# A change to a kernel

A Trainium2 kernel in raw Bass. Each change is traced through the code before it is run; then its result is given, and at the end why.

## The inputs

From the reference program:

~~~python
D_MODEL = 1024
BATCH = 1
SEQ = 512
DEPTH = 2
CHUNK = 64
CONV_W = 4
BR_W = 512
N_BRANCH = 3
DN_HEADS = 4
DN_DK = 128
DN_DV = 128
LRU_W = BR_W
LRU_BLOCKS = 8
LRU_BLK = LRU_W // LRU_BLOCKS
LRU_C = 8.0
LA_HEADS = 8
LA_HD = 64
LA_PAST = 8
LA_BAND = (LA_PAST + 1) * CHUNK
REL_CLIP = 128
MEM_LEN = 256
XA_HEADS = 4
XA_HD = D_MODEL // XA_HEADS
D_FF = 2816
ALPHA = (2 * DEPTH) ** 0.25
BETA = (8 * DEPTH) ** -0.25
LN_EPS = 1e-5
NORM_EPS = 1e-6
NEG_INF = -1e30
SPLITS = (DN_HEADS * DN_DK, DN_HEADS * DN_DK, DN_HEADS * DN_DV, DN_HEADS * DN_DV,
          DN_HEADS, DN_HEADS, LRU_W, LRU_W, LA_HEADS * LA_HD, LA_HEADS * LA_HD,
          LA_HEADS * LA_HD, N_BRANCH * D_MODEL)
N_IN = sum(SPLITS)
kernel_name = "hybrid_deltanet_rglru_chunkattn_deepnorm"
~~~

The reference program's inputs, by name, type and shape:

~~~text
x: float32 [1, 512, 1024]
mem: float32 [1, 256, 1024]
ln_g: float32 [2, 4, 1024]
ln_b: float32 [2, 4, 1024]
ffn_w12: float32 [2, 2, 1024, 5632]
ffn_w3: float32 [2, 2, 2816, 1024]
mix_w_in: float32 [2, 1024, 7688]
dn_conv_w: float32 [2, 4, 1536]
dn_a_log: float32 [2, 4]
dn_dt_bias: float32 [2, 4]
dn_norm_w: float32 [2, 128]
lru_conv_w: float32 [2, 4, 512]
lru_conv_b: float32 [2, 512]
lru_gate_w: float32 [2, 2, 8, 64, 64]
lru_gate_b: float32 [2, 2, 512]
lru_lambda: float32 [2, 512]
la_rel_bias: float32 [2, 8, 257]
w_branch: float32 [2, 3, 512, 1024]
mix_w_out: float32 [2, 1024, 1024]
xa_wq: float32 [2, 1024, 1024]
xa_wkv: float32 [2, 1024, 2048]
xa_wo: float32 [2, 1024, 1024]
~~~

## The kernel

This version passes the check below. Parts that the changes do not touch are left out, as marked.

~~~python
from contextlib import ExitStack
import numpy as np
import concourse.bass as bass
from concourse import mybir
F32 = mybir.dt.float32
F32R = mybir.dt.float32r
ALU = mybir.AluOpType
ACT = mybir.ActivationFunctionType
AX = mybir.AxisListType
P = 128
DEPTH = 2
SEQ = 512
# ... lines 13 to 17 left out
KB = BRW // P
NBR = 3
HA = 8
HDA = 64
# ... lines 22 to 46 left out
    def add(kind, a, b, at=0, ends=True):
# ... lines 48 to 96 left out
    at = DN_PE.index((h, step))
# ... lines 98 to 133 left out
def tokens(half):
    return slice(0, SEQ) if half is None else slice(half * HALF, (half + 1) * HALF)
# ... lines 136 to 156 left out
        self.sem, self.per_layer, self.start = handle, per_layer, start
# ... lines 158 to 161 left out
        self.sem, self.steps, self.next, self.start = handle, steps, 0, start
# ... lines 163 to 174 left out
        self.eng, self.sem, self.n = eng, handle, 0
# ... lines 176 to 228 left out
CORE = {x for h in range(HN) for x in pe_core(h, lambda s: []) + pe_tail(h, [])}
LRU_BESIDE_DVE = ({4 * p + 5 + n: ("conv", p, n) for p in range(KB) for n in range(4)}
                  | {4 * p + 21 + n: ("g_arg", p, n) for p in range(KB) for n in range(2)}
                  | {4 * p + 24: ("g_gate", p, 0) for p in range(KB)})
LRU_BESIDE_ACT = {4 * p + 4: ("x", p) for p in range(KB)} | {4 * p + 20: ("g_sq", p) for p in range(KB)} | {
    4 * p + 23: ("g_th", p) for p in range(KB)}
LRU_BESIDE_END = 4 * (KB - 1) + 25
LRU_ACT = [(f"{x}{p}",) for p in range(KB) for x in ("g_sq", "g_th")]
LRU_ACT += [(f"{x}{p}",) for p in range(KB) for x in ("r", "i", "a", "s", "sq")]
LRU_ACT += [(f"q{p}",) for p in range(KB)] + [(f"y_hi{p}",) for p in range(KB)]
LRU_DVE = [(f"conv{p}",) for p in range(KB)] + [(f"{x}{p}",) for p in range(KB) for x in ("g_arg", "g_gate")]
LRU_DVE += [(f"{x}{p}",) for p in range(KB) for x in ("q", "xi")]
LRU_DVE += [(x,) for p in range(KB) for x in ([f"h{p}", f"y{p}"] + ([f"y_lo{p - 1}"] if p else []))] + [(f"y_lo{KB - 1}",)]
def trunk(nc, xT, memT, stream, par_d, ba_w_d, gate_w_d, table_d, const_d, ext_d, outT):
    with ExitStack() as ctx:
        def sem(name):
            return ctx.enter_context(nc.semaphore(name))
        def sb(name, shape, dt=F32, scope=ctx):
            return scope.enter_context(nc.sbuf_tensor(name, shape, dt))
        xf = sb("xf", [P, KD, SEQ])
        xh = sb("xh", [P, KD, SEQ], F32R)
        xl = sb("xl", [P, KD, SEQ], F32R)
        raw = sb("raw", [P, SLOTS, UNIT])
        wh = sb("wh", [P, SLOTS, UNIT], F32R)
# ... lines 253 to 259 stand in the diff
        ones = sb("ones", [P, P])
        mean_w = sb("mean_w", [P, P])
        eps_rms = sb("eps_rms", [P, 1])
        eps_l2 = sb("eps_l2", [P, 1])
        eps_0 = sb("eps_0", [P, 1])
        stat = sb("stat", [P, 5, CH])
        rooted = sb("rooted", [P, 1])
        rms_w = sb("rms_w", [P, 1])
        with ExitStack() as ffn:
# ... lines 269 to 274 stand in the diff
            ycl = sb("ycl", [P, 2 * KB, SEQ], F32R, mix)
            rows = sb("rows", [P, SEQ], F32, mix)
            cols = sb("cols", [P, 3, CH, HN], F32, mix)
            hc2 = [sb(f"hc{n}", [P, 2, CH], F32, mix) for n in range(2)]
            rates = sb("rates", [P, 3, CH], F32, mix)
            sb("mix_fill", [P, 8], F32, mix)
            lam = sb("lam", [P, 8, KB], F32, mix)
            nea = sb("nea", [32, 2], F32, mix)
            with ExitStack() as att:
                aq = sb("aq", [P, KB, SEQ], F32, att)
                ak = sb("ak", [P, KB, SEQ], F32, att)
                av = sb("av", [P, CH, BRW], F32, att)
                bias = sb("bias", [P, HA, 2 * P], F32, att)
                ext = sb("ext", [HA, 3 * P - 1], F32, att)
                sc = sb("sc", [P, CH, SEQ], F32, att)
                pt = sb("pt", [P, CH, SEQ], F32, att)
                neg_max = sb("neg_max", [P, HA * CH], F32, att)
                row_sum = sb("row_sum", [P, HA * CH], F32, att)
                inv_sum = sb("inv_sum", [P, HA * CH], F32, att)
                lc = sb("lc", [P, KB, SEQ], F32, att)
            gt = sb("gt", [P, 2, SEQ], F32, mix)
            with ExitStack() as lru:
                lr = sb("lr", [P, KB, SEQ], F32, lru)
                li = sb("li", [P, KB, SEQ], F32, lru)
            with ExitStack() as dn:
                yah = sb("yah", [P, KB, SEQ], F32R, dn)
                yal = sb("yal", [P, KB, SEQ], F32R, dn)
                with ExitStack() as heads:
# ... lines 303 to 314 left out
                with ExitStack() as mrg:
                    mh = sb("mh", [P, KD, SEQ], F32R, mrg)
                    ml = sb("ml", [P, KD, SEQ], F32R, mrg)
        with ExitStack() as xa:
            mraw = sb("mraw", [P, KD, MEM], F32, xa)
            meh = sb("meh", [P, KD, MEM], F32R, xa)
            mel = sb("mel", [P, KD, MEM], F32R, xa)
            xk = sb("xk", [P, KD, MEM], F32, xa)
            xq = sb("xq", [P, KD, SEQ], F32, xa)
            oh = sb("oh", [P, KD, SEQ], F32R, xa)
            ol = sb("ol", [P, KD, SEQ], F32R, xa)
            x_negmax = sb("x_negmax", [P, HX * CH], F32, xa)
            x_sum = sb("x_sum", [P, HX * CH], F32, xa)
            x_inv = sb("x_inv", [P, HX * CH], F32, xa)
        xv = mraw[:, :, :].rearrange("p k m -> p (k m)").rearrange("p (a f) -> p a f", a=KM)
        lx, lg = xf[:, 0:KB, :], xf[:, KB:2 * KB, :]
        ba_w = sc[:, 0, :].rearrange("p (k m) -> p k m", k=KD)
        row_f = pt[0:HN, 0, :]
        tt = tmp[3].rearrange("p (c m) -> p c m", c=CH)
        ident = const[:, C_ID:C_ID + P]
        flip = const[:, C_FLIP:C_FLIP + P]
        causal = const[:, C_CAUSAL:C_CAUSAL + P]
        def level_mask(s):
            m = const[:, C_LEVEL + s * P:C_LEVEL + (s + 1) * P]
            return m.rearrange("p (a b) -> p a b", a=1).broadcast_to([P, CH, P])
        x_loaded = [sem(f"x_loaded{n}") for n in range(2)]
        const_loaded, par_loaded = sem("const_loaded"), sem("par_loaded")
        mix_par_loaded = [sem(f"mix_par_loaded{n}") for n in range(3)]
        ext_stored, bias_loaded, mem_loaded, out_stored = sem("ext_stored"), sem("bias_loaded"), sem("mem_loaded"), sem("out_stored")
        unit_loaded = [sem(f"unit_loaded{s}") for s in range(SLOTS)]
# ... lines 345 to 350 stand in the diff
        silu_th = Signal(sem("silu_th"), 2 * KF)
        inner_hi = Signal(sem("inner_hi"), 2 * KF)
        inner_lo = Signal(sem("inner_lo"), 2 * KF)
        y_sq, y_added = StepSignal(sem("y_sq"), LN_TILES), StepSignal(sem("y_added"), LN_ADDS)
        sq_added = StepSignal(sem("sq_added"), LN_SQ_ADDS)
        ahead_ready, ahead_evicted = (StepSignal(sem(n), LN_AHEAD) for n in ("ahead_ready", "ahead_evicted"))
        means_ready, sums_ready, variance, deviation = (
            StepSignal(sem(n), LN_STATS) for n in ("means_ready", "sums_ready", "variance", "deviation"))
        rate_ready, rate_spread = (StepSignal(sem(n), LN_RATES) for n in ("rate_ready", "rate_spread"))
        x_whole = Signal(sem("x_whole"), KD)
        centred, affine = (StepSignal(sem(n), LN_ROWS) for n in ("centred", "affine"))
        x_hi, x_lo = (StepSignal(sem(n), LN_ROWS, start=2 * KD) for n in ("x_hi", "x_lo"))
        ext_padded = Signal(sem("ext_padded"), 1)
        bias_flipped, bias_copied, bias_copied_late = (
            Signal(sem(n), c) for n, c in (("bias_flipped", 4), ("bias_copied", 2), ("bias_copied_late", 2)))
        bias_masked = Signal(sem("bias_masked"), 1)
        scores = Signal(sem("scores"), HA * CH)
        biased, row_max = Signal(sem("biased"), HA * CH), Signal(sem("row_max"), HA * CH)
        exps, probs = Signal(sem("exps"), HA * CH), Signal(sem("probs"), HA * CH)
        turned, turned_out = Signal(sem("turned"), HA * CH), Signal(sem("turned_out"), HA * CH)
        att_out = Signal(sem("att_out"), HA, start=1)
        yc_hi, yc_lo = Signal(sem("yc_hi"), KB), Signal(sem("yc_lo"), KB)
        lru_act, lru_dve = StepSignal(sem("lru_act"), LRU_ACT), StepSignal(sem("lru_dve"), LRU_DVE)
        lru_gates = Signal(sem("lru_gates"), 2 * KB)
# ... lines 375 to 387 left out
        acc = ctx.enter_context(nc.psum_tensor("acc", [P, 4, SEQ], F32))
        aux = ctx.enter_context(nc.psum_tensor("aux", [P, 4, SEQ], F32))
        B4, B5, B6, B7 = (aux[:, n, :] for n in range(4))
        def half_bank(norm, d, half):
            if half != 1:
                return acc[:, d % 4, :]
            return aux[:, 1, :] if d == KD - 1 else acc[:, SPLIT[norm].index(d), :]
        def spread_bank(half, x):
            return aux[:, x if half == 1 else 2 + x, :]
# ... lines 397 to 405 left out
        block = ctx.enter_context(nc.Block())
        @block.sync
        def _(sp):
            x_rows = xT.rearrange("(k p) t -> p k t", p=P)
            for s in range(SLOTS):
                sp.dma_start(raw[:, s, :], stream[s]).then_inc(unit_loaded[s], 16)
                if 1 <= s < 3:
                    sp.dma_start(xf[:, :, tokens(s - 1)], x_rows[:, :, tokens(s - 1)]).then_inc(x_loaded[s - 1], 16)
            with sp.Fori(1, ROUNDS) as i:
                for s in range(SLOTS):
                    sp.wait_ge(unit_split, i * SLOTS + (s - SLOTS + 1))
                    sp.dma_start(raw[:, s, :], stream[i * SLOTS + s]).then_inc(unit_loaded[s], 16)
            out_rows = outT.rearrange("(k p) t -> p k t", p=P)
            for half in range(2):
                for d in range(KD):
                    sp.wait_ge(affine.sem, affine.after(DEPTH - 1, 3, half, d))
                    sp.dma_start(out_rows[:, d, tokens(half)], xf[:, d, tokens(half)]).then_inc(out_stored, 16)
            sp.wait_ge(out_stored, 2 * KD * 16)
        @block.gpsimd
        def _(pool):
            pool.dma_start(const[:, :], const_d).then_inc(const_loaded, 16)
            pool.memset(ones[:, :], 1.0).then_inc(consts_set, 1)
            pool.memset(mean_w[:, :], 1.0 / DM).then_inc(consts_set, 1)
            pool.memset(eps_rms[:, :], NORM_EPS).then_inc(consts_set, 1)
# ... lines 430 to 435 stand in the diff
                pool.tensor_scalar(wh[:, s, :], raw[:, s, :], 1.0, 0.0, ALU.mult, ALU.add).then_inc(hi_step, 1)
                pool.wait_ge(hi_step, i * SLOTS + (s + 1 - by_act))
                low(s)
            def rounds(first, last, by_act):
                with pool.Fori(first, last) as i:
                    for s in range(SLOTS):
                        pool.wait_ge(unit_loaded[s], i * 16 + 16)
                        wait_apart(pool, unit_begun, i * SLOTS + (s - SLOTS + 2))
                        split(i, s, by_act)
            for s in range(SLOTS):
                pool.wait_ge(unit_loaded[s], 16)
                split(0, s, 0)
            for l in range(DEPTH):
                keys = l * LAYER_ROUNDS + UNIT0["mem_k"] // SLOTS
                rounds(max(l * LAYER_ROUNDS, 1), keys, l * KD)
                for n in range(KD):
                    wait_apart(pool, hi_by_act, l * KD + n + 1)
                    low(n % SLOTS)
                rounds(keys + KD // SLOTS, (l + 1) * LAYER_ROUNDS, (l + 1) * KD)
        @block.tensor
        def _(pe):
            def mm(out, w, x, start=True, stop=True):
                return pe.matmul(out, w, x, start=start, stop=stop, skip_group_check=True)
            def three(out, w_hi, w_lo, x_hi_, x_lo_, start, stop, begins=False, low_ready=None):
                first = mm(out, w_hi, x_hi_, start, False)
                if begins:
                    first.then_inc(unit_begun, 1)
                mm(out, w_lo, x_hi_, False, False)
                if low_ready is not None:
                    low_ready()
                return mm(out, w_hi, x_lo_, False, stop)
            def unit_here(layer, u):
                pe.wait_ge(unit_split, layer * UNITS + (u + 1))
            def unit(out, s, k_tiles, at, rhs, start, stop, ready=None, begins=True):
                for n, k in enumerate(k_tiles):
                    low_ready = None if ready is None else ready(k)
                    c = slice((at + n) * P, (at + n + 1) * P)
# ... lines 473 to 482 left out
            def free_bank(l, name, t):
                sig, base = (freed_d, FREE_D[name]) if OWNER[name] == "d" else (freed_a, FREE_A[name])
                pe.wait_ge(sig.sem, sig.at(l, base) + t)
            def simple_tile(l, name, n, ready=None, cols=slice(0, SEQ), rhs=of_x, i=0):
# ... lines 487 to 496 left out
            def first_pairs(l, name, half, ready, groups, behind, begins=True):
                low_ready, low_waited = {}, set()
                for at, group in enumerate(groups + [[]]):
                    for n, k in group:
# ... lines 501 to 504 left out
                        c = slice(k * P, (k + 1) * P)
                        first = mm(acc[:, n, tokens(half)], wh[:, n, c], xh[:, k, tokens(half)], k == 0, False)
                        if begins and k == 0 and n == 0 and half != 1:
                            first.then_inc(unit_begun, 1)
                        mm(acc[:, n, tokens(half)], wl[:, n, c], xh[:, k, tokens(half)], False, False)
                    for n, k in groups[at - 1] if at else []:
# ... lines 511 to 513 left out
                        mm(acc[:, n, tokens(half)], wh[:, n, k * P:(k + 1) * P], xl[:, k, tokens(half)], False, k == KD - 1)
# ... lines 515 to 548 left out
            def half_sums(l, norm, half):
                pe.wait_ge(sq_added.sem, sq_added.after(l, *tile_before(norm, KD - 1, half)))
                for n, c in enumerate(chunks(half)):
                    mm(aux[:, 0, n:n + 1], sq_sum[:, c * P:(c + 1) * P], mean_w[:, 0:1], n == 0, False)
                pe.wait_ge(y_added.sem, y_added.after(l, norm, KD - 1, half))
                for n, c in enumerate(chunks(half)):
                    last = mm(aux[:, 0, 2 + n:3 + n], y_sum[:, c * P:(c + 1) * P], mean_w[:, 0:1], False, True)
                means_ready.done(last, norm, half)
                pe.wait_ge(y_sq.sem, y_sq.after(l, norm, KD - 1, half))
                for n, c in enumerate(chunks(half)):
                    last = mm(aux[:, 0, n:n + 1], tmp[3][:, c * P:(c + 1) * P], mean_w[:, 0:1], False, True)
                sums_ready.done(last, norm, half)
            def half_spread(l, norm, half):
                for x in range(2):
                    pe.wait_ge(rate_ready.sem, rate_ready.after(l, norm, half, x))
                    for c in chunks(half):
                        last = mm(spread_bank(half, x)[:, c * P:(c + 1) * P], stat[:, 3 + x, c:c + 1].broadcast_to([P, P]), ident)
                    rate_spread.done(last, norm, half, x)
            def split_tiles(l, name, norm, pieces):
                tiles_ = SPLIT[norm]
                for half in range(2):
                    steps = [(d, u, k, at, ready) for d in tiles_ for u, k, at, ready in pieces(d)]
                    for n, (d, u, k, at, ready) in enumerate(steps):
# ... lines 572 to 580 left out
                        c = slice(at * P, (at + 1) * P)
# ... lines 582 to 628 left out
            def attention(l):
# ... lines 630 to 633 left out
                for n in range(4):
                    unit_here(l, UNIT0["att_v"] + n)
                    for t in range(CH):
                        if n == 0:
                            free_bank(l, "att_v", t - 3)
                        for m in range(2):
                            k, c = 2 * n + m, slice(m * BRW, (m + 1) * BRW)
                            tok = slice(t * P, (t + 1) * P)
                            o = acc[:, t, :]
                            first = mm(o, xh[:, k, tok], wh[:, n, c], k == 0, False)
                            if t == 0 and m == 0:
                                first.then_inc(unit_begun, 1)
                            mm(o, xh[:, k, tok], wl[:, n, c], False, False)
                            last = mm(o, xl[:, k, tok], wh[:, n, c], False, k == KD - 1)
                        if n == 3:
                            last.then_inc(acc_ready.sem, 1)
                pe.wait_ge(rows_ready.sem, rows_ready.at(l, 1))
                for c in range(CH):
                    last = pe.transpose(tiles(B6)[:, c, :], rows[:, c * P:(c + 1) * P], ident)
                last.then_inc(rows_turned.sem, 1)
                pe.wait_ge(cols_ready.sem, cols_ready.at(l, 1))
                pe.wait_ge(freed_a.sem, freed_a.at(l, FREE_A["att_v"] + CH))
                pe.wait_ge(bias_loaded, l * 16 + 16)
                for m in range(4):
                    mm(aux[:, m, :], flip, bias[:, 2 * m:2 * m + 2, :]).then_inc(bias_flipped.sem, 1)
# ... lines 659 to 669 stand in the diff
                    if n < 2:
                        pe.wait_ge(bias_copied_late.sem, bias_copied_late.at(l, n + 1))
                    if n >= 2:
                        pe.wait_ge(turned_out.sem, turned_out.at(l, n - 1))
                    for j in range(i + 1):
                        last = pe.transpose(aux[:, 2 + n % 2, j * P:(j + 1) * P], sc[:, i, j * P:(j + 1) * P], ident)
                    last.then_inc(turned.sem, 1)
                def values(h):
                    bank = acc[HDA * (h % 2):HDA * (h % 2) + HDA, (h // 2) % 2, :]
                    pe.wait_ge(turned_out.sem, turned_out.at(l, CH * (h + 1)))
                    if h % 2 == 0 and h >= 4:
                        pe.wait_ge(yc_lo.sem, yc_lo.at(l, h // 2 - 1))
                    for j in range(CH):
                        last = mm(bank[:, j * P:SEQ], av[:, j, h * HDA:(h + 1) * HDA], pt[:, j, j * P:SEQ],
                                  j == 0, j == CH - 1)
                    last.then_inc(att_out.sem, 1)
                def lru_part(n):
                    j, part = divmod(n, CH)
                    o = acc[:, 2 + j % 2, :]
                    if part == 0:
                        unit_here(l, UNIT0["lru_x"] + j)
                        if j >= 2:
                            pe.wait_ge(freed_a.sem, freed_a.at(l, FREE_A["lru_x"] + j - 1))
                    k = part * (KD // CH)
                    last = unit(o, j % SLOTS, range(k, k + KD // CH), k, of_x, part == 0, part == CH - 1,
                                begins=part == 0)
                    if part == CH - 1:
# ... lines 697 to 712 left out
            def rg_lru(l):
                pe.wait_ge(lru_dve.sem, lru_dve.after(l, f"conv{KB - 1}"))
                pe.wait_ge(mix_par_loaded[0], l * 16 + 16)
                for p in range(KB):
                    if p >= 2:
                        pe.wait_ge(lru_dve.sem, lru_dve.after(l, f"xi{p - 2}"))
                    for g in range(2):
                        mm(aux[:, 2 * (p % 2) + g, :], gate_w[:, g, p, :], lc[:, p, :]).then_inc(lru_gates.sem, 1)
# ... lines 721 to 726 left out
            def ba_product(l):
                pe.wait_ge(mix_par_loaded[1], l * 16 + 16)
                for k in range(KD):
                    last = mm(B7[0:64, :], ba_w[:, k, :], xf[:, k, :], k == 0, k == KD - 1)
                last.then_inc(ba_ready.sem, 1)
            mixer = [(t, part) for t in range(len(MIXER)) for part in range(PARTS[t])]
            mixer_at = [0]
            def fill(l, parts, branch_a=False):
                for _ in range(parts):
                    if mixer_at[0] == len(mixer):
                        return
                    t, part = mixer[mixer_at[0]]
# ... lines 739 to 742 left out
                    if part == 0:
# ... lines 744 to 747 left out
                        else:
                            pe.wait_ge(freed_a.sem, freed_a.at(l, FREE_A["mixer"] + MIXER_A[t - 4]))
# ... lines 750 to 752 left out
                    if (kind, a, b, part) == ("up", 1, 0, 0):
                        pe.wait_ge(lru_dve.sem, lru_dve.after(l, "y_lo3"))
                    at += part * PART
                    k = (KB * a if kind == "up" else 0) + part * PART
                    last = unit(o, u % SLOTS, range(k, k + PART), at, of_y if kind == "up" else of_x, part == 0,
                                part == PARTS[t] - 1, begins=at == 0)
                    if part == PARTS[t] - 1:
                        last.then_inc(acc_ready.sem, 1)
            def delta(l):
# ... lines 762 to 768 left out
                def spread(n, x, step):
                    filled(n, step)
                    for c in range(CH):
                        last = mm(tiles(B5)[:, c, :], rates[:, x, c:c + 1].broadcast_to([P, P]), ident)
                    done(last, n, step)
                def columns(x, of):
                    for c in range(CH):
                        last = mm(B5[:, x * CH + c:x * CH + c + 1], of[:, c * P:(c + 1) * P], rms_w[:, :] if x == 2 else ones[:, 0:1])
# ... lines 777 to 780 left out
                def beside(s, n, p):
                    if s == 1 and n < HN:
                        if n:
                            dve(n - 1, "qk")
                        done(mm(B5, ident[0:HN, n:n + 1].broadcast_to([HN, P]), rows[0:HN, :]), n, "decay_rows")
# ... lines 786 to 808 left out
                def keys_by_keys(n):
# ... lines 810 to 813 left out
                    for c in range(CH):
                        tok = slice(c * P, (c + 1) * P)
                        last = mm(tiles(B4)[:, c, :], k[:, tok], k[:, tok])
# ... lines 817 to 827 left out
                for h in range(HN):
# ... lines 829 to 840 left out
                    for c in range(CH):
                        tok = slice(c * P, (c + 1) * P)
                        last = mm(tiles(B5)[:, c, :], dc[:, 1, tok], dc[:, 0, tok])
# ... lines 844 to 851 left out
                    for s in range(1, LEVELS):
# ... lines 853 to 863 left out
                        for c in range(CH):
                            last = mm(tiles(B4)[:, c, :], tiles(tmp[1])[:, c, :], tiles(tmp[0])[:, c, :])
# ... lines 866 to 873 left out
                        if s < LEVELS - 1:
                            for c in range(CH):
                                last = mm(tiles(B7)[:, c, :], tt[:, c, :], tiles(tmp[2])[:, c, :])
                            done(last, h, f"q{s}")
                        for c in range(CH):
                            last = mm(tiles(B6)[:, c, :], tiles(tmp[2])[:, c, :], tt[:, c, :])
# ... lines 880 to 882 left out
                    for c in range(CH):
                        last = mm(tiles(B4)[:, c, :], kg[:, c, :], tt[:, c, :])
# ... lines 885 to 888 left out
                    for c in range(CH):
# ... lines 890 to 895 left out
                        last = mm(o, tt[:, c, :], vk[:, c, :], True, c == 0)
                        if c:
                            last = mm(o, tiles(tmp[2])[:, c, :], state[:, :], False, True)
# ... lines 899 to 906 left out
                        if c:
                            mm(o, state[:, :], dc[:, 0, c * P:(c + 1) * P], True, False)
                        done(mm(o, vn[:, :], qk[:, c, :], c == 0, True), h, f"o{c}")
                        if c < CH - 1:
                            done(mm(B7[:, 0:P], kd[:, c, :], vn[:, :]), h, f"s{c}")
                        if c == 1 and h + 1 < HN:
                            keys_turned(h + 1)
            def delta_end(l):
                fill(l, parts_before(HN - 1, "rms_cols"))
                pe.wait_ge(dn_act.sem, dn_act.after(l, HN - 1, "o_sq"))
                for c in range(CH):
                    last = mm(B5[:, 2 * CH + c:2 * CH + c + 1], lr[:, HN - 1, c * P:(c + 1) * P], rms_w[:, :])
# ... lines 919 to 921 left out
                for c in range(CH):
                    last = mm(tiles(B5)[:, c, :], rates[:, 2, c:c + 1].broadcast_to([P, P]), ident)
# ... lines 924 to 942 left out
            def memory_keys(l):
                pe.wait_ge(mem_lo.sem, mem_lo.at(l, 1))
                for n in range(KD):
                    simple_tile(l, "mem_k", n, cols=slice(0, MEM), rhs=lambda k: (meh[:, k, :], mel[:, k, :]))
            def memory_values(l, k):
                unit_here(l, UNIT0["mem_v"] + k)
                for t in range(4):
                    if k == 0:
                        free_bank(l, "mem_v", t - 3)
                    tok = slice((t // 2) * P, (t // 2 + 1) * P)
                    c = slice((t % 2) * SEQ, (t % 2 + 1) * SEQ)
                    s = k % SLOTS
                    first = mm(acc[:, t, :], meh[:, k, tok], wh[:, s, c], k == 0, False)
                    if t == 0:
                        first.then_inc(unit_begun, 1)
                    mm(acc[:, t, :], meh[:, k, tok], wl[:, s, c], False, False)
                    last = mm(acc[:, t, :], mel[:, k, tok], wh[:, s, c], False, k == KD - 1)
                    if k == KD - 1:
                        last.then_inc(acc_ready.sem, 1)
            def query_part(l, n, part):
                if part == 0:
                    before = FREE_A["mem_v"] + n + 1 if n < 2 else FREE_A["x_qb"] + n - 1
                    pe.wait_ge(freed_a.sem, freed_a.at(l, before))
                    unit_here(l, UNIT0["x_qb"] + n)
                k = part * (KD // X_PARTS)
                last = unit(acc[:, n % 2, :], n % SLOTS, range(k, k + KD // X_PARTS), k, of_x, part == 0,
                            part == X_PARTS - 1, begins=part == 0)
                if part == X_PARTS - 1:
# ... lines 971 to 975 left out
            def out_ahead(l, n, head):
                if head == 0:
                    pe.wait_ge(freed_a.sem, freed_a.at(l, FREE_A["x_qb"] + 2 + n + 1))
# ... lines 979 to 981 left out
            def cross_attention(l):
                first_halves(l, "x_qa", 2)
                memory_keys(l)
                def score(n):
                    h, i = divmod(n, CH)
                    if i == 0:
                        evicted = FREE_A["mem_k"] + 2 * h + 2 if h < 2 else FREE_A["x_qb"] + 2 * h - 2
                        pe.wait_ge(freed_a.sem, freed_a.at(l, evicted))
                    if n >= 2:
                        pe.wait_ge(x_exps.sem, x_exps.at(l, n - 1))
                    for m in range(2):
                        last = mm(aux[:, n % 2, 0:MEM], xq[:, 2 * h + m, i * P:(i + 1) * P], xk[:, 2 * h + m, :], m == 0, m == 1)
                    last.then_inc(x_scores.sem, 1)
                def turn(n):
# ... lines 996 to 998 left out
                    for j in range(KM):
                        last = pe.transpose(aux[:, 2 + n % 2, j * P:(j + 1) * P], x_sc(n)[:, j * P:(j + 1) * P], ident)
                    last.then_inc(x_turned.sem, 1)
                def values(h):
                    pe.wait_ge(x_turned_out.sem, x_turned_out.at(l, CH * (h + 1)))
                    if h == 0:
                        pe.wait_ge(freed_a.sem, freed_a.at(l, FREE_A["mem_v"] + 4))
                    for m in range(2):
                        if h:
                            pe.wait_ge(xo_lo.sem, xo_lo.at(l, 2 * h + m - 1))
                        for j in range(KM):
                            f = slice((2 * h + m) * P, (2 * h + m + 1) * P)
                            last = mm(acc[:, 2 + m, :], xv[:, j, f], tmp[2 + j][:, :], j == 0, j == KM - 1)
# ... lines 1012 to 1014 left out
                for n in range(HX * CH):
                    for k in X_VALUES.get(n, ()):
                        memory_values(l, k)
                    for tile, part in X_QUERIES.get(n, ()):
                        query_part(l, tile, part)
# ... lines 1020 to 1034 left out
                        last = unit(acc[:, n % 4, :], n % SLOTS, range(KD), 0, of_o, True, True)
                    last.then_inc(acc_ready.sem, 1)
                split_tiles(l, "x_out", 2, lambda d: [(UNIT0["x_out"] + d, k, k, None) for k in range(KD)])
            pe.sem_inc(att_out.sem, 1)
            pe.sem_inc(x_att_out.sem, 1)
            pe.sem_inc(unit_begun, 1)
            pe.wait_ge(consts_set, 6)
            pe.wait_ge(const_loaded, 16)
            for l in range(DEPTH):
                mixer_at[0] = 0
                ffn(l, 0, 0)
                attention(l)
                rg_lru(l)
                delta(l)
                merge(l)
                wait_apart(pe, freed_a.sem, freed_a.at(l, FREE_A["mixer"] + MIXER_A[-1]))
                mixer_out(l)
                cross_attention(l)
                x_out_projection(l)
                ffn(l, 1, 3)
            half_sums(DEPTH - 1, 3, 1)
            half_spread(DEPTH - 1, 3, 1)
        HALF_STEP = 0.5 * 0.5 / ALPHA
        GATE_STEP = 0.5 / ALPHA
        GELU_IN = float(np.sqrt(2.0 / np.pi))
# ... lines 1060 to 1065 stand in the diff
                act.wait_ge(acc_ready.sem, acc_ready.at(l, TILE0[name] + 1) + n)
            def ffn_inner(l, which):
                up = f"ffn_up{which}"
                with act.Fori(0, KF // 2) as i:
                    for m in range(2):
                        tile_ready(l, up, i * 4 + 2 * m)
                        act.wait_ge(freed_d.sem, freed_d.at(l, FREE_D[up] + 2 * m) + i * 4)
                        fn(tmp[0][:, :], acc[:, 2 * m, :], ACT.Tanh, scale=0.5).then_inc(silu_th.sem, 1)
                        act.wait_ge(freed_d.sem, freed_d.at(l, FREE_D[up] + 2 * m + 2) + i * 4)
                        fn(hh[:, i * 2 + m, :], tmp[2][:, :], ACT.Copy).then_inc(inner_hi.sem, 1)
            def out_projection(l, name, norm):
                def square(d, half):
                    if half == 0:
                        act.wait_ge(ahead_evicted.sem, ahead_evicted.after(l, norm, d, 0))
                    else:
                        act.wait_ge(freed_d.sem, freed_d.at(l, FREE_D[name] + 1 + d))
                    if d >= 2:
                        act.wait_ge(sq_added.sem, sq_added.after(l, *tile_before(norm, d, half)))
                    t = tokens(half)
                    dst = sq_sum if d == 0 else tmp[3] if d == KD - 1 else aux[:, 0, :]
                    y_sq.done(fn(dst[:, t], xf[:, d, t], ACT.Square), norm, d, half)
                for _, d, half in tile_steps(norm):
                    if half != 1:
                        square(d, half)
                fn(rooted[:, :], eps_l2[:, :], ACT.Sqrt, bias=eps_0[:, :])
                return square
            def layer_norm(l, norm, square, loads=None):
                def root(half):
                    cs = slice(chunks(half)[0], chunks(half)[-1] + 1)
                    act.wait_ge(variance.sem, variance.after(l, norm, half))
                    deviation.done(fn(stat[:, 2, cs], stat[:, 2, cs], ACT.Sqrt, bias=eps_0[:, :]), norm, half)
                def row(d, half):
                    t = tokens(half)
                    act.wait_ge(centred.sem, centred.after(l, norm, half, d))
                    c = norm * KD + d
                    affine.done(fn(xf[:, d, t], xf[:, d, t], ACT.Identity, scale=par[:, P_LNG + c:P_LNG + c + 1],
                                   bias=par[:, P_LNB + c:P_LNB + c + 1]), norm, half, d)
                    if (l, norm) == (DEPTH - 1, 3):
                        return
                    act.wait_ge(affine.sem, affine.after(l, norm, half, d))
                    x_hi.done(fn(xh[:, d, t], xf[:, d, t], ACT.Copy), norm, half, d)
                root(0)
                act.wait_ge(par_loaded, l * 16 + 16)
                for step in LN_ORDER[norm][2:]:
                    if step == "s1":
                        root(1)
                        fn(rooted[:, :], eps_l2[:, :], ACT.Tanh)
                        if loads is not None:
                            loads(l)
                    elif isinstance(step, int):
                        row(step, 0)
                    elif step[0] == "t":
                        square(int(step[1]), 1)
                for d in range(KD):
                    row(d, 1)
# ... lines 1121 to 1128 stand in the diff
                    tile_ready(l, "att_v", t)
                    fn(av[:, t, :], acc[:, t, :], ACT.Copy).then_inc(freed_a.sem, 1)
                act.wait_ge(lam_arg.sem, lam_arg.at(l, 1))
                fn(lam[:, 2, :], lam[:, 1, :], ACT.Exp, scale=-1.0).then_inc(lam_exp.sem, 1)
                act.wait_ge(cols_ready.sem, cols_ready.at(l, 1))
                fn(cols[:, 2, :, :], cols[:, 0, :, :], ACT.Exp).then_inc(cols_exp.sem, 1)
                for m in range(2):
                    act.wait_ge(bias_flipped.sem, bias_flipped.at(l, m + 3))
                    fn(bias[:, 2 * m + 4:2 * m + 6, :], aux[:, m + 2, :].rearrange("p (h k) -> p h k", h=2),
                       ACT.Copy).then_inc(bias_copied_late.sem, 1)
                def turned_copy(n):
                    h, i = divmod(n, CH)
                    act.wait_ge(turned.sem, turned.at(l, n + 1))
                    act.wait_ge(att_out.sem, att_out.at(l, h))
                    fn(pt[:, 0:i + 1, i * P:(i + 1) * P], tiles(aux[:, 2 + n % 2, :])[:, 0:i + 1, :],
                       ACT.Copy).then_inc(turned_out.sem, 1)
                def out_copy(pair):
                    act.wait_ge(att_out.sem, att_out.at(l, 2 * pair + 2))
                    fn(ych[:, KB + pair, :], acc[:, pair % 2, :], ACT.Copy).then_inc(yc_hi.sem, 1)
                for n in range(HA * CH):
                    i = n % CH
                    act.wait_ge(row_max.sem, row_max.at(l, n + 1))
                    s = sc[:, i, 0:(i + 1) * P]
                    fn(s, s, ACT.Exp, bias=neg_max[:, n:n + 1], accum_out=row_sum[:, n:n + 1]).then_inc(exps.sem, 1)
# ... lines 1153 to 1161 left out
            def lru_beside(l, n):
                step, p = LRU_BESIDE_ACT.get(n, (None, None))
                if step == "x":
                    tile_ready(l, "lru_x", p)
                    fn(lx[:, p, :], acc[:, 2 + p % 2, :], ACT.Copy).then_inc(freed_a.sem, 1)
                elif step == "g_sq":
# ... lines 1168 to 1171 left out
                    fn(lg[:, p, :], acc[:, 2 + p % 2, :], ACT.Copy).then_inc(freed_a.sem, 1)
                elif step == "g_th":
                    act.wait_ge(lru_dve.sem, lru_dve.after(l, f"g_arg{p}"))
                    lru_act.done(fn(tmp[1][:, :], tmp[0][:, :], ACT.Tanh, scale=GELU_IN), f"g_th{p}")
            def rg_lru(l):
# ... lines 1177 to 1182 left out
                for p in range(KB):
                    r_in, i_in = (aux[:, 2 * (p % 2) + g, :] for g in range(2))
                    act.wait_ge(lru_gates.sem, lru_gates.at(l, 2 * p + 1))
                    done(fn(lr[:, p, :], r_in, ACT.Tanh, scale=0.5, bias=lam[:, 6, p:p + 1]), f"r{p}")
                    act.wait_ge(lru_gates.sem, lru_gates.at(l, 2 * p + 2))
                    done(fn(i_in, i_in, ACT.Tanh, scale=0.5, bias=lam[:, 7, p:p + 1]), f"i{p}")
                    own(f"r{p}")
                    done(fn(lx[:, p, :], lr[:, p, :], ACT.Exp, scale=lam[:, 4, p:p + 1], bias=lam[:, 4, p:p + 1]), f"a{p}")
                    done(fn(r_in, lr[:, p, :], ACT.Tanh, scale=lam[:, 5, p:p + 1], bias=lam[:, 5, p:p + 1]), f"s{p}")
# ... lines 1192 to 1196 left out
                for p in range(KB):
                    dve(f"q{p}")
                    done(fn(lr[:, p, :], lr[:, p, :], ACT.Sqrt, scale=0.25, bias=eps_0[:, :]), f"q{p}")
                mixer_tile(l, 2)
                mixer_tile(l, 3)
                for p in range(KB):
# ... lines 1203 to 1205 left out
                    done(fn(ych[:, p, :], tmp[p % 2][:, :], ACT.Copy), f"y_hi{p}")
            def delta_rows(l):
                act.wait_ge(row_arg.sem, row_arg.at(l, 1))
                fn(tmp[1][0:HN, :], tmp[0][0:HN, :], ACT.Exp, scale=-1.0)
                fn(nea[0:HN, 0:1], par[0:HN, P_ALOG:P_ALOG + 1], ACT.Exp).then_inc(row_exp.sem, 1)
                fn(rows[32:32 + HN, :], B7[32:32 + HN, :], ACT.Tanh, scale=0.5).then_inc(beta_th.sem, 1)
            def mixer_tile(l, t):
                kind, a, b = MIXER[t][:3]
                tile_ready(l, "mixer", t)
                if kind == "proj":
# ... lines 1216 to 1219 left out
                    fn(dx[:, b, :] if b < 3 else dz[:, a % 2, :], acc[:, t % 4, :], ACT.Copy).then_inc(freed_a.sem, 1)
# ... lines 1221 to 1229 left out
                fn(gt[:, slot, :], acc[:, t % 4, :], ACT.Tanh, scale=0.5).then_inc(freed_a.sem, 1)
# ... lines 1231 to 1236 left out
            def delta(l):
# ... lines 1238 to 1247 left out
                def z_tanh(p):
                    done(fn(lr[:, p, :], dz[:, p % 2, :], ACT.Tanh, scale=0.5), p, "z_th")
                def y_high(p):
                    dve(p, "y")
                    done(fn(yah[:, p, :], li[:, p, :], ACT.Copy), p, "y_hi")
                def beside(s, n, p):
                    dc, hc = dc2[n % 2], hc2[n % 2]
                    if s == 1 and n < HN:
# ... lines 1256 to 1260 left out
                        done(fn(y_sum[:, :], dc[:, 1, :], ACT.Tanh, scale=0.5), n, "th1")
                    if s == 2 and n < HN:
# ... lines 1263 to 1270 left out
                        done(fn(sq_sum[:, :], dc[:, 0, :], ACT.Tanh, scale=0.5), n, "th0")
# ... lines 1272 to 1274 left out
                    if s == 4:
# ... lines 1276 to 1280 left out
                        if n < HN:
                            dve(n, "conv2")
                            done(fn(y_sum[:, :], dc[:, 2, :], ACT.Tanh, scale=0.5), n, "th2")
                        if p >= 0:
                            z_tanh(p)
                def keys_out(n):
                    pe_(n, "k_turned")
                    for c in range(CH):
                        last = fn(kg[:, c, :], tiles(B4)[:, c, :], ACT.Identity, scale=cols[:, 2, c, n:n + 1],
# ... lines 1290 to 1294 left out
                for h in range(HN):
                    pe_(h, "v_turned")
                    done(fn(vk[:, :, :], tiles(B6), ACT.Copy, scale=0.5), h, "vk")
                    pe_(h, "inv0_turned")
                    done(fn(tmp[0][:, :], B4, ACT.Copy), h, "inv0")
                    for s in range(1, LEVELS):
                        pe_(h, f"p{s}")
                        done(fn(tmp[2][:, :], B4, ACT.Copy), h, f"p{s}")
                        beside(s, h + 1, h - 1)
                    pe_(h, "w")
                    done(fn(tmp[2][:, :], B4, ACT.Copy, scale=-1.0), h, "w")
# ... lines 1306 to 1310 left out
                    done(fn(li[:, h, :], B5, ACT.Copy), h, "o")
# ... lines 1312 to 1316 left out
            def merge(l):
                def split(d):
                    act.wait_ge(merged.sem, merged.at(l, d + 1))
                    fn(mh[:, d, :], xf[:, d, :], ACT.Copy).then_inc(merged_hi.sem, 1)
# ... lines 1321 to 1330 left out
            def memory_split(l):
                act.wait_ge(mem_loaded, l * 16 + 16)
                fn(meh[:, :, :], mraw[:, :, :], ACT.Copy).then_inc(mem_hi.sem, 1)
            def cross_attention(l):
                def query_out(name, n, d, bank):
                    tile_ready(l, name, n)
                    fn(xq[:, d, :], acc[:, bank, :], ACT.Copy, scale=(DM // HX) ** -0.5).then_inc(freed_a.sem, 1)
                def high(n):
# ... lines 1339 to 1341 left out
                    fn(wh[:, n % SLOTS, :], raw[:, n % SLOTS, :], ACT.Copy).then_inc(hi_by_act, 1)
# ... lines 1343 to 1345 left out
                for n in range(KD):
# ... lines 1347 to 1349 left out
                    fn(xk[:, n, :], acc[:, n % 4, 0:MEM], ACT.Copy).then_inc(freed_a.sem, 1)
                def turned_copy(n):
# ... lines 1352 to 1354 left out
                    for j in range(KM):
                        last = fn(tmp[2 + j][:, i * P:(i + 1) * P], aux[:, 2 + n % 2, j * P:(j + 1) * P], ACT.Copy)
                    last.then_inc(x_turned_out.sem, 1)
                def out_copy(h):
                    for m in range(2):
                        act.wait_ge(x_att_out.sem, x_att_out.at(l, 2 * h + m + 1))
                        fn(oh[:, 2 * h + m, :], acc[:, 2 + m, :], ACT.Copy).then_inc(xo_hi.sem, 1)
                for n in range(HX * CH):
# ... lines 1363 to 1365 left out
                    fn(x_sc(n), aux[:, n % 2, 0:MEM], ACT.Exp, bias=x_negmax[:, n:n + 1],
# ... lines 1367 to 1371 left out
                    if n == X_VALUES_OUT:
                        for t in range(4):
                            tile_ready(l, "mem_v", t)
                            fn(xv[:, t // 2, (t % 2) * SEQ:(t % 2 + 1) * SEQ], acc[:, t, :], ACT.Copy).then_inc(freed_a.sem, 1)
# ... lines 1376 to 1384 left out
            act.sem_inc(freed_a.sem, 4)
            for half in range(2):
                act.wait_ge(x_loaded[half], 16)
                for k in range(KD):
                    fn(xh[:, k, tokens(half)], xf[:, k, tokens(half)], ACT.Copy).then_inc(x_hi.sem, 1)
# ... lines 1390 to 1416 left out
        def _(dve):
# ... lines 1418 to 1422 left out
            def low(dst, whole, high):
                return tt_(dst, whole, high.bitcast(F32), ALU.subtract)
# ... lines 1425 to 1436 left out
            def out_projection(l, name, norm, factor, parts=False):
                def tile(d, half):
# ... lines 1439 to 1466 left out
                    sq_added.done(tt_(sq_sum[:, t], sq_sum[:, t], aux[:, 0, t], ALU.add), norm, d, half)
# ... lines 1468 to 1471 left out
            def layer_norm(l, norm, tile):
                def sums(half):
                    cs = slice(chunks(half)[0], chunks(half)[-1] + 1)
                    mean, sq = aux[:, 0, 2:4], aux[:, 0, 0:2]
# ... lines 1476 to 1481 left out
                def rates_of(half):
                    cs = slice(chunks(half)[0], chunks(half)[-1] + 1)
# ... lines 1484 to 1527 left out
            def attention(l):
# ... lines 1529 to 1533 left out
                for m in range(2):
                    dve.wait_ge(bias_flipped.sem, bias_flipped.at(l, m + 1))
                    dve.tensor_copy(bias[:, 2 * m:2 * m + 2, :], aux[:, m, :].rearrange("p (h k) -> p h k", h=2)).then_inc(bias_copied.sem, 1)
# ... lines 1537 to 1548 left out
                for n in range(HA * CH):
                    h, i = divmod(n, CH)
                    bank = aux[:, n % 2, :]
                    if n >= CH:
                        dve.wait_ge(turned.sem, turned.at(l, n - CH + 1))
                    dve.wait_ge(scores.sem, scores.at(l, n + 1))
                    if i >= 2:
                        far = slice(0, (i - 1) * P)
                        ts_(sc[:, i, far], bank[:, far], bias[:, h, 0:1], None, ALU.add)
                    near = slice(max(i - 1, 0) * P, (i + 1) * P)
# ... lines 1559 to 1572 left out
            def conv_part(n, dst, src, weight, add=None):
                if n == 0:
                    if add is None:
                        return ts_(dst, src, weight(3), None, ALU.mult)
                    return ts_(dst, src, weight(3), add, ALU.mult, ALU.add)
                return stt_(dst[:, n:], src[:, 0:SEQ - n], weight(3 - n), dst[:, n:], ALU.mult, ALU.add)
# ... lines 1579 to 1592 left out
            def lru_beside(l, n):
                step, p, part = LRU_BESIDE_DVE.get(n, (None, None, None))
                if step == "conv":
                    dve.wait_ge(freed_a.sem, freed_a.at(l, FREE_A["lru_x"] + p + 1))
                    ins = conv_part(part, lc[:, p, :], lx[:, p, :], lambda tap: col(P_LCW + 4 * p + tap), col(P_LCB + p))
                    link(ins) if part < 3 else lru_dve.done(ins, f"conv{p}")
                elif step == "g_arg":
                    if part == 0:
                        dve.wait_ge(lru_act.sem, lru_act.after(l, f"g_sq{p}"))
                        link(ts_(tmp[0][:, :], tmp[0][:, :], 0.044715, 1.0, ALU.mult, ALU.add))
                    else:
                        dve.wait_ge(freed_a.sem, freed_a.at(l, FREE_A["lru_g"] + p + 1))
# ... lines 1605 to 1608 left out
            def rg_lru(l):
# ... lines 1610 to 1617 left out
                for p in range(KB):
                    act_(f"sq{p}")
                    done(stt_(lr[:, p, :], tmp[2 + p % 2][:, :], 1.0, aux[:, 2 * (p % 2), :], ALU.add, ALU.mult), f"q{p}")
                    done(stt_(li[:, p, :], aux[:, 2 * (p % 2) + 1, :], 1.0, lc[:, p, :], ALU.add, ALU.mult), f"xi{p}")
# ... lines 1622 to 1635 left out
            def delta_rows(l):
                link(dve.memset(rows[:, :], 0.0))
                r = slice(0, HN)
# ... lines 1639 to 1646 left out
                for c in range(CH):
                    tok = slice(c * P, (c + 1) * P)
                    link(dve.tensor_tensor_scan(rows[r, tok], ones[r, :], row_f[:, tok], 0.0, ALU.mult, ALU.add))
                dve.wait_ge(beta_th.sem, beta_th.at(l, 1))
                b = slice(32, 32 + HN)
# ... lines 1652 to 1656 left out
            def mixer_tile(l, t):
                r, d = MIXER[t][1:3]
                g = INDEX["gate", r, d]
                dve.wait_ge(freed_a.sem, freed_a.at(l, FREE_A["mixer"] + MIXER_A[g]))
# ... lines 1661 to 1676 left out
            def head_conv(l, n, m):
                dve.wait_ge(freed_a.sem, freed_a.at(l, FREE_A["mixer"] + MIXER_A[INDEX["proj", n, m]]))
# ... lines 1679 to 1824 left out
            def cross_attention(l):
# ... lines 1826 to 1833 left out
                for n in range(HX * CH):
                    dve.wait_ge(x_scores.sem, x_scores.at(l, n + 1))
                    dve.tensor_reduce(x_negmax[:, n:n + 1], aux[:, n % 2, 0:MEM], AX.X, ALU.max, negate=True).then_inc(x_row_max.sem, 1)
# ... lines 1837 to 1843 left out
            dve.wait_ge(consts_set, 6)
# ... lines 1845 to 1869 left out
def pack(x, mem, ln_g, ln_b, ffn_w12, ffn_w3, mix_w_in, dn_conv_w, dn_a_log, dn_dt_bias, dn_norm_w, lru_conv_w,
# ... lines 1871 to 1889 left out
    for l in range(DEPTH):
# ... lines 1891 to 1902 left out
        for kind, a, b, _, at in MIXER:
# ... lines 1904 to 1930 left out
        for n in range(2 * KB):
            half = slice(64 * (n % 2), 64 * (n % 2) + 64)
# ... lines 1933 to 1954 left out
~~~

## The check

Each version is built for the chip and then run in the instruction-level simulator with its race detector on. The run must end, and the outputs must be finite and agree with the reference within bounds. A version can fail by a data race, a semaphore race, a deadlock, NaN or inf, wrong values, a read of memory that it has not written, or a refusal by the build. The simulator fills memory that was never written with NaN and refuses most reads of bytes that still belong to an earlier tile.

## Change 1, to the kernel above

~~~diff
--- before.py
+++ after.py
@@ -253,7 +253,8 @@
         wl = sb("wl", [P, SLOTS, UNIT], F32R)
         const = sb("const", [P, CONST])
         par = sb("par", [P, PAR])
-        sb("par_fill", [P, 40])
+        head_scale = sb("head_scale", [P, 2])
+        sb("par_fill", [P, 38])
         tmp = [sb(f"tmp{n}", [P, SEQ]) for n in range(4)]
         y_sum = sb("y_sum", [P, SEQ])
         sq_sum = sb("sq_sum", [P, SEQ])
@@ -269,6 +270,8 @@
             hh = sb("hh", [P, KF, SEQ], F32R, ffn)
             hl = sb("hl", [P, KF, SEQ], F32R, ffn)
         with ExitStack() as mix:
+            with ExitStack() as odd_heads:
+                aq_odd = sb("aq_odd", [P, KB, SEQ], F32, odd_heads)
             ych = sb("ych", [P, 2 * KB, SEQ], F32R, mix)
             with ExitStack() as lru_w:
                 gate_w = sb("gate_w", [P, 2, KB, P], F32, lru_w)
@@ -345,6 +348,7 @@
         hi_step, unit_split, unit_begun = sem("hi_step"), sem("unit_split"), sem("unit_begun")
         hi_by_act = sem("hi_by_act")
         consts_set, waited_apart = sem("consts_set"), sem("waited_apart")
+        head_scale_set = sem("head_scale_set")
         acc_ready = Signal(sem("acc_ready"), TILES)
         freed_d = Signal(sem("freed_d"), FREED_D, start=4)
         freed_a = Signal(sem("freed_a"), FREED_A, start=4)
@@ -430,6 +434,13 @@
             pool.memset(eps_l2[:, :], 4 * NORM_EPS).then_inc(consts_set, 1)
             pool.memset(eps_0[:, :], 0.0).then_inc(consts_set, 1)
             pool.memset(rms_w[:, :], 4.0 / P).then_inc(consts_set, 1)
+            pool.wait_ge(consts_set, 6)
+            for odd in range(2):
+                for part in range(2):
+                    if odd or part:
+                        pool.wait_ge(head_scale_set, 2 * odd + part)
+                    rows_ = slice(HDA * part, HDA * part + HDA)
+                    pool.memset(head_scale[rows_, odd:odd + 1], HDA ** -0.5 if part == odd else 0.0).then_inc(head_scale_set, 1)
             def low(s):
                 pool.tensor_tensor(wl[:, s, :], raw[:, s, :], wh[:, s, :].bitcast(F32), ALU.subtract).then_inc(unit_split, 1)
             def split(i, s, by_act):
@@ -659,11 +670,11 @@
                 pe.wait_ge(bias_copied.sem, bias_copied.at(l, 2))
                 def score(n):
                     h, i = divmod(n, CH)
-                    rows_ = slice(HDA * (h % 2), HDA * (h % 2) + HDA)
+                    q_of = aq_odd if h % 2 else aq
                     if n >= 2:
                         pe.wait_ge(biased.sem, biased.at(l, n - 1))
-                    mm(aux[:, n % 2, 0:(i + 1) * P], aq[rows_, h // 2, i * P:(i + 1) * P],
-                       ak[rows_, h // 2, 0:(i + 1) * P]).then_inc(scores.sem, 1)
+                    mm(aux[:, n % 2, 0:(i + 1) * P], q_of[:, h // 2, i * P:(i + 1) * P],
+                       ak[:, h // 2, 0:(i + 1) * P]).then_inc(scores.sem, 1)
                 def turn(n):
                     h, i = divmod(n, CH)
                     pe.wait_ge(probs.sem, probs.at(l, n + 1))
@@ -1060,6 +1071,7 @@
         @block.scalar
         def _(act):
             chain = Chain(act, act_step)
+            act.wait_ge(head_scale_set, 4)
             def fn(out, in_, func, **kw):
                 return act.activation(out, in_, func, **kw)
             def tile_ready(l, name, n):
@@ -1121,8 +1133,11 @@
             def attention(l):
                 for n in range(2 * KB):
                     tile_ready(l, "att_qk", n)
-                    dst, scale = (aq[:, n, :], HDA ** -0.5) if n < KB else (ak[:, n - KB, :], 1.0)
-                    fn(dst, acc[:, n % 4, :], ACT.Copy, scale=scale).then_inc(freed_a.sem, 1)
+                    if n < KB:
+                        fn(aq[:, n, :], acc[:, n % 4, :], ACT.Copy, scale=head_scale[:, 0:1])
+                        fn(aq_odd[:, n, :], acc[:, n % 4, :], ACT.Copy, scale=head_scale[:, 1:2]).then_inc(freed_a.sem, 1)
+                    else:
+                        fn(ak[:, n - KB, :], acc[:, n % 4, :], ACT.Copy).then_inc(freed_a.sem, 1)
                     if n == KB - 1:
                         delta_rows(l)
                 for t in range(CH):
~~~

### Trace

1. Hunks in order.
- 253: new SBUF tensor `head_scale` [128, 2] fp32; `par_fill` shrinks from 40 to 38 columns.
- 269: new `aq_odd` [128, KB, SEQ] fp32 in a scope `odd_heads` that closes before `ych` is allocated.
- 345: new semaphore `head_scale_set`.
- 430: GpSimd waits `consts_set >= 6`, then runs four memsets into `head_scale`, chained on `head_scale_set`.
- 659: `score` contracts over all 128 partitions, with `aq` for even heads and `aq_odd` for odd heads.
- 1060: ScalarE waits `head_scale_set >= 4` at its start.
- 1121: each q tile is evicted twice with `ACT.Copy` and a pointer scale; the `freed_a` increment moves to the second copy; k tiles lose `scale=1.0`.

2. Layout. 2 + 38 = 40 columns, so the column total stays. `aq_odd` is freed before `ych` is allocated, so it starts where `ych` starts. With KB = 512/128 = 4 it spans 4·512·4 = 8192 bytes. `ych` spans 8·512·4 = 16384 bytes. So `aq_odd` aliases `ych[:, 0:4, :]`, and also the front of `hh`, whose scope closed at the same base. `aq_odd` does not raise the peak.

3. The memsets. `consts_set` has six increments: `ones`, `mean_w`, `eps_rms`, `eps_l2`, `eps_0`, `rms_w`. The wait for 6 is on the total and is met.
- (odd 0, part 0): no wait, partitions 0–63, column 0 = 0.125, count 1.
- (0, 1): waits for 1, partitions 64–127, column 0 = 0, count 2.
- (1, 0): waits for 2, partitions 0–63, column 1 = 0, count 3.
- (1, 1): waits for 3, partitions 64–127, column 1 = 0.125, count 4.

Each increment follows a wait on the previous value, so each value has one source. All 128×2 elements are written before ScalarE passes `wait_ge(head_scale_set, 4)`. GpSimd needs nothing from ScalarE before that point, so no cycle forms.

4. Arithmetic. For even h, `aq` holds 0.125·q on rows 0–63 and zero on rows 64–127. The 128-row contraction against `ak[:, h // 2, ...]` leaves only head h's term. For h = 1, `aq_odd[:, 0]` keeps rows 64–127; for h = 7, `aq_odd[:, 3]` does the same. The zeros multiply finite k values that were fully written. Output shape stays [128, (i+1)·128], at most one bank at i = 3. The scores are unchanged.

5. Does the PE read `aq` or `aq_odd` before they are written? `aq_odd[:, n]` carries the `freed_a` increment for n = 0..3. The PE waits `freed_a.at(l, FREE_A["att_v"] + CH)` before the bias flips and the scores, which counts evictions through the last `av` copy. `aq[:, n]` has no increment of its own. It is covered only through later ScalarE increments. The Trainium skill, page "PSUM — Partial Sum Buffer", says ScalarE's queue is strict FIFO and that an engine-attached update fires on that instruction's completion. It does not state completion order outright. Here twelve incrementing ScalarE instructions lie behind the first `aq` write, nine behind the last one, with semaphore waits between them. The number of increments per tile is still one, so all `FREE_A` counts hold.

6. Bank release. `acc[:, n % 4, :]` is now read twice by ScalarE, and the release rides on the second read. Both reads are on one engine, so there is no two-engine bank collision. The first read being finished by then rests on the same FIFO order as step 5.

7. Is `aq_odd` overwritten while scores still read it? The writers of `ych` are `out_copy`, into `ych[:, KB + pair, :]` (bytes 8192–16383, outside the alias), and `rg_lru`, into `ych[:, p, :]` for p = 0..3 (inside it). ScalarE reaches `rg_lru` after its loop has waited `row_max.at(l, n + 1)` up to n = 31. VectorE waits `scores.at(l, n + 1)` in that trip. It also waits `lru_gates`, issued by the PE after all of `attention(l)`, and the same skill page says matmuls complete in program order. Score 31 (h = 7, `aq_odd[:, 3]`) is therefore done before `y_hi0`.

8. Does the write of `aq_odd` hit earlier live data? The bytes last held `hh[:, 0:4]`, read by the down projection of `ffn(l, 0, 0)`. The write waits `tile_ready(l, "att_qk", n)`, an increment on a later matmul, so those reads have completed. Layer 0's `ych` reads in the mixer precede layer 1's q tiles in the same way. ScalarE's own `hh` writes were waited on by the PE through `inner_hi`; those wait lines are left out.

9. Stale-name reads. `aq_odd[:, 0..3]` is written whole before its first read in each layer. `ych[:, 0..3]` is rewritten whole by `y_hi{p}` before the "up" tiles, which wait `y_lo3`. `hh` is rewritten by the next `ffn_inner`. No read meets another tensor's bytes.

10. Operand legality of the matmul. Both operands are fp32 in SBUF and start at partition 0 with K = 128, so the tile position matches their start partitions. `aq_odd` is written and read as F32; its bytes are read as F32R only under `ych` after a fresh write.

11. Operand legality of the copy. The new form is `ACT.Copy` with `scale=head_scale[:, 0:1]`, a [128, 1] fp32 SBUF pointer, 4-byte aligned at both columns. The Trainium skill, page "ScalarE activation tables: per-element evaluation and per-set limits", says scale and bias may be immediates or per-partition SBUF pointers whichever table is read. It also notes that the compiler back end gives Copy special operand handling, without saying what that handling is. The printed code uses `ACT.Identity` wherever the scale is a pointer, but each complete call there also passes a pointer bias, so the choice may concern the bias. The general statement permits the new operand, and no printed line shows a refusal.

12. Weighing. No fault follows from the printed lines. The open risks, in the order they would be met, are a build refusal of Copy with a pointer scale (step 11), then a race report on the unsignalled `aq` write (step 5). The riskiest new access is the `aq_odd` alias over `ych[:, 0:4]` and `hh`. It is closed on the write side by `tile_ready(l, "att_qk", n)` and on the overwrite side by `act.wait_ge(lru_gates.sem, lru_gates.at(l, 2 * p + 1))`. The forecast is a pass.

Verdict before the run: it passes the check (chance of passing: 72 in 100).

### Result

The version failed with a data race.

~~~text
RaceCondition: Serialization hazard (Pool instruction with Q7 core 0 writing SBUF partitions 64-79 then Pool instruction with Q7 core 4 writing SBUF partitions 64-79): the earlier instruction is Pool instruction #15 and engine Pool is only synchronized with Pool instructions through #14 when the current instruction issues; two Q7 cores both reading, or both writing, the same 16 SBUF partitions at the same time can corrupt data and hang the Pool engine (seen on trn2 hardware). Make the Pool engine wait for the earlier instruction's completion before it issues the current one.
Earlier instruction:
I-152 :  PL Memset wait:S[head_scale_set]>=3 out=[dt.float32@head_scale_set+129:[[2, 64], [1, 1]]] mode=Const constant=1040187392  update:S[head_scale_set]++1
Current instruction:
I-154 :  PL TensorScalarPtr wait:S[unit_loaded0]>=16 out=[dt.float32r@wh_set:[[4096, 128], [1, 1024]]] in=[dt.float32@raw_set:[[4096, 128], [1, 1024]], 1, 0] op0=AluOpType.mult reverse0=False op1=AluOpType.add reverse1=False apply_transpose=False is_tensor_scalar_addr=False is_scalar_tensor_tensor=False is_tensor_tensor_scan=False negate_second_output=False  update:S[hi_step]++1
~~~

## Trying a fix

The earlier instruction is the fourth memset, `odd = 1`, `part = 1`: offset 129 is 64·2 + 1, hence partition 64, column 1, and 1040187392 is the bit pattern of 0.125. Q7 cores are counted from the operand's start, so core 0 writes partitions 64–79. The current instruction is the first `pool.tensor_scalar(wh[:, s, :], ...)`, starting at partition 0, where core 4 writes 64–79. It waits only on `unit_loaded0`, which a load increments. The memset itself waits for `head_scale_set` 3, covering instructions through #14; nothing on Pool waits for its own increment to 4, and ScalarE's wait orders only ScalarE. The loop added by the change set this off. Pool must wait for 4 after the loop, before any 128-partition instruction. The other three memsets are already waited for.

~~~diff
--- before.py
+++ after.py
@@ -442,4 +442,5 @@
                     rows_ = slice(HDA * part, HDA * part + HDA)
                     pool.memset(head_scale[rows_, odd:odd + 1], HDA ** -0.5 if part == odd else 0.0).then_inc(head_scale_set, 1)
+            pool.wait_ge(head_scale_set, 4)
             def low(s):
                 pool.tensor_tensor(wl[:, s, :], raw[:, s, :], wh[:, s, :].bitcast(F32), ALU.subtract).then_inc(unit_split, 1)
~~~

The four memsets supply exactly four increments, so the new wait is met and leaves no half-tile memset in flight when the first split issues. It depends on Pool alone, adds no cycle and takes no space. Later code was hidden by this failure: the `aq` copy without an increment, and `aq_odd` over `ych`, `hh` and `mraw`. The unsignalled copy resembles the printed `tmp[1]` Exp in `delta_rows`, and the alias looks ordered, so a pass is likely. Chance of passing: 83 in 100.

The patched version passed the check.

The run confirms that `pool.wait_ge(head_scale_set, 4)` cures the reported hazard and that the later code raised none; the patched version was not run on a chip. It gives up only the overlap of the last memset with the first split, which was the fault, and keeps the whole change. The same wait directly before the first `split(0, s, 0)` loop would serve equally.

## Why change 1 failed

The deciding rule comes from the message: two Q7 cores must not both write, or both read, the same 16 partitions at once, even in different tensors. The Trainium skill, page "GPSIMD Engine Reference", agrees that consecutive Pool instructions are no barrier between cores. Before the change, the memsets ahead of `split` all spanned 128 partitions from partition 0, as the splits do, so each partition stayed on one core. The message reports corruption and hangs on trn2.

The trace in hindsight. Step 3 followed the four memsets among themselves and on to ScalarE: "All 128×2 elements are written before ScalarE passes `wait_ge(head_scale_set, 4)`". It never visited the Pool instruction after the fourth memset. It assumed that only the reader of `head_scale` needed the last increment. Step 12's "No fault follows from the printed lines" is therefore false: the fourth memset and the first `pool.tensor_scalar` are both printed, with no wait for `head_scale_set` 4 on Pool between them.

Step 5's counts, twelve and nine, cover `freed_a` only; `delta_rows` adds `row_exp` and `beta_th`, giving fourteen and eleven. Step 10 omits that those bytes are also read as F32R under `hh`. Step 11 is wrong that the printed code uses `ACT.Identity` wherever the scale is a pointer: `rg_lru` also passes pointer scales, `lam[:, 4, p:p + 1]` to `ACT.Exp` and `lam[:, 5, p:p + 1]` to `ACT.Tanh`. Step 2's list of aliases omits `mraw`, the first tensor of the `xa` scope, which starts at the same base. The waits that order the load of `mraw` stand in lines left out, so for that alias only the passing run shows the order.

Step 12's two risks, Copy with a pointer scale and the unsignalled `aq` write, both stand in the patched version, so the check objected to neither.

To carry over. When a change adds a Pool compute instruction whose operand starts at another partition than those of the Pool instructions that may be in flight beside it, see whether two different cores would both write, or both read, the same 16 partitions. If so, Pool needs a wait on the earlier instruction's completion between them, even where they touch different tensors. In a semaphore chain, look at who waits for the last increment on the same engine.
